# A change to a kernel

A Trainium2 kernel in Tile for eight cores. Each change is traced through the code before it is run; then its result is given, and at the end why.

## The inputs

From the reference program:

~~~python
D_MODEL = 1024
BATCH = 1
SEQ = 256
DEPTH = 1
GRID_W = 64
CTX_LEN = 256
HEAD_DIM = 64
RWKV_WIDTH = D_MODEL
RWKV_HEADS = RWKV_WIDTH // HEAD_DIM
DECAY_LORA = 64
ICLR_LORA = 64
GATE_LORA = 128
GN_EPS = 64e-5
NORM_EPS = 1e-12
CONV_WIDTH = D_MODEL
CONV_GROUPS = CONV_WIDTH // HEAD_DIM
CONV_K = 3
N_EXPERTS = 32
TOP_K = 4
D_FF = D_MODEL
SWIGLU_LIMIT = 7.0
SWIGLU_ALPHA = 1.702
MOE_BLOCK = 256
RMS_EPS = 1e-6
K_OFF = 0
V_OFF = K_OFF + RWKV_WIDTH
DECAY_OFF = V_OFF + RWKV_WIDTH
ICLR_OFF = DECAY_OFF + 2 * DECAY_LORA
STATE_COLS = ICLR_OFF + 2 * ICLR_LORA
R_OFF = STATE_COLS
GLORA_OFF = R_OFF + RWKV_WIDTH
SHIFT_COLS = GLORA_OFF + GATE_LORA
CONV_OFF = SHIFT_COLS
GATE_OFF = CONV_OFF + 3 * CONV_WIDTH
N_IN = GATE_OFF + 2 * D_MODEL
kernel_name = 'hybrid_rwkv7_shortconv_moe_diffusion_block'
~~~

The reference program's inputs, by name, type and shape, before any split over the cores:

~~~text
x: bfloat16 [1, 256, 1024]
c: bfloat16 [1, 1024]
ctx: bfloat16 [1, 256, 1024]
c_ctx: bfloat16 [1024]
w_ada: bfloat16 [1, 1024, 6144]
b_ada: bfloat16 [1, 6144]
norm_pre_mix: bfloat16 [1, 1024]
norm_post_mix: bfloat16 [1, 1024]
norm_pre_ffn: bfloat16 [1, 1024]
norm_post_ffn: bfloat16 [1, 1024]
w_in: bfloat16 [1, 1024, 8576]
mu_shift: bfloat16 [1, 3456]
w0: bfloat16 [1, 2, 1024]
w_decay_up: bfloat16 [1, 2, 64, 1024]
a0: bfloat16 [1, 2, 1024]
w_iclr_up: bfloat16 [1, 2, 64, 1024]
k_k: bfloat16 [1, 1024]
k_a: bfloat16 [1, 1024]
r_k: bfloat16 [1, 16, 64]
w_gate_up: bfloat16 [1, 128, 1024]
ln_x_w: bfloat16 [1, 1024]
ln_x_b: bfloat16 [1, 1024]
conv_w: bfloat16 [1, 3, 1024]
w_out: bfloat16 [1, 1024, 1024]
w_router: bfloat16 [1, 1024, 32]
b_router: bfloat16 [1, 32]
w_exp_in: bfloat16 [1, 32, 1024, 2048]
b_exp_in: bfloat16 [1, 32, 2048]
w_exp_out: bfloat16 [1, 32, 1024, 1024]
b_exp_out: bfloat16 [1, 32, 1024]
~~~

## The kernel

This version passes the check below. Parts that the changes do not touch are left out, as marked.

~~~python
import contextlib
import math
import numpy as np
import concourse.bass as bass
import concourse.tile as tile
from concourse import mybir
BF = mybir.dt.bfloat16
F16 = mybir.dt.float16
F32 = mybir.dt.float32
OP = mybir.AluOpType
AF = mybir.ActivationFunctionType
GROUPS = [list(range(8))]
CEXP = 0.5 * math.exp(-0.5)
LN16 = math.log(16.0)
LN32 = math.log(32.0)
NSLOT = 128
NPRE = 5
def input_shard_spec():
    a = ("core_a", "core_b", "hbm")
    return {
        "w_ada": (None, None, a), "b_ada": (None, a),
        "w_decay_up": (None, None, None, a), "w_iclr_up": (None, None, None, a),
        "w0": (None, None, a), "a0": (None, None, a),
        "k_k": (None, a), "k_a": (None, a), "r_k": (None, a, None),
        "w_gate_up": (None, None, a), "ln_x_w": (None, a), "ln_x_b": (None, a),
        "conv_w": (None, None, a), "w_out": (None, a, None),
        "w_exp_in": (None, a, None, None), "b_exp_in": (None, a, None),
        "w_exp_out": (None, a, None, None), "b_exp_out": (None, a, None),
    }
# ... lines 30 to 45 left out
C_ID, C_ST16, C_STR, C_INC, C_OFF, C_TRI, C_ONE, C_IOTA, C_BLK = 0, 1, 2, 4, 6, 16, 17, 18, 19
def _sel_table():
    t = np.zeros((128, 8), np.float32)
    p = np.arange(128)
    for j in range(4):
        t[:, j] = p % 4 == j
    t[:, 4] = p % 2 == 0
    t[:, 5] = p % 2 == 1
    t[:, 6] = p < 64
    t[:, 7] = p >= 64
    return t
def kernel(tc, ins, outs):
    nc = tc.nc
    V, S, G, T, SY = nc.vector, nc.scalar, nc.gpsimd, nc.tensor, nc.sync
# ... lines 60 to 64 left out
    def cost(eng, o, fast=False):
        n = 1
        for v in o.shape[1:]:
            n *= v
        load[eng] += 0.04 + n * 0.00086 if eng == "S" else 0.06 + n * (0.0006 if fast else 0.00105)
    def tt(eng, o, a, b, op):
        if eng is V:
            cost("V", o, True)
        return eng.tensor_tensor(out=o, in0=a, in1=b, op=op)
    def ts(eng, o, a, s1, op0, s2=None, op1=None):
        if eng is V:
            cost("V", o, True)
        if op1 is None:
            return eng.tensor_scalar(out=o, in0=a, scalar1=s1, scalar2=None, op0=op0)
        return eng.tensor_scalar(out=o, in0=a, scalar1=s1, scalar2=s2, op0=op0, op1=op1)
    def stt(o, a, s, b, op0, op1):
        cost("V", o)
        return V.scalar_tensor_tensor(out=o, in0=a, scalar=s, in1=b, op0=op0, op1=op1)
    def act(o, i, f, **k):
        cost("S", o)
        return S.activation(o, i, f, **k)
    def mm(o, l, r, start=True, stop=True, **k):
        return T.matmul(o, l, r, start=start, stop=stop, **k)
    def evac(o, i, scale=None):
        n = 1
        for v in o.shape[1:]:
            n *= v
        if load["S"] + n * 0.00086 <= load["V"] + n * 0.00105:
            cost("S", o)
            return S.activation(o, i, AF.Copy) if scale is None else act(o, i, AF.Copy, scale=scale)
        cost("V", o)
        return V.tensor_copy(o, i) if scale is None else V.tensor_scalar(out=o, in0=i, scalar1=scale, scalar2=None, op0=OP.mult)
    def rebalance():
        load["V"] = load["S"] = 0.0
    w1 = ins["w_exp_in"][0]
    w2 = ins["w_exp_out"][0]
    with tc.tile_pool(name="glob", bufs=1) as gp, tc.tile_pool(name="wexp", bufs=5) as wp:
        cst = gp.tile([128, 20, 128], F16, name="cst")
        ident = cst[:, C_ID, :]
        x2T = gp.tile([128, 8, 32], F32, name="x2T")
        g2n = gp.tile([128, 8], F32, name="g2n")
        h2all = gp.tile([128, 2, 1024], F16, name="h2all")
        gall = gp.tile([128, 2, 4], F32, name="gall")
        wchunks = {}
        def load_chunk(e, part):
            t = wp.tile([128, 8192], BF, name="wc", tag="wc")
            if part < 2:
                v = t[:].rearrange("p (k f) -> p k f", k=4)
                SY.dma_start(v, w1[e, part * 512:(part + 1) * 512, :].rearrange("(k p) f -> p k f", p=128))
            else:
                v = t[:].rearrange("p (k f) -> p k f", k=8)
                SY.dma_start(v, w2[e].rearrange("(k p) f -> p k f", p=128))
            wchunks[e, part] = v
        with contextlib.ExitStack() as mctx:
            mp = mctx.enter_context(tc.tile_pool(name="mix", bufs=1))
            pp = mctx.enter_context(tc.tile_pool(name="psm", bufs=8, space=bass.MemoryType.PSUM))
            mac = tc.tile_pool(name="mixa", bufs=1)
            ma = mac.__enter__()
            def bank(dt=F32):
                return pp.tile([128, 512 if dt == F32 else 1024], dt, name="bk", tag="bk")
            prm = mp.tile([128, 128], BF, name="prm")
            rows = {}
            nrow = [0]
            def prow(key, ap, n, eng):
                rows[key] = nrow[0]
                eng.dma_start(prm[nrow[0]:nrow[0] + n, :], ap)
                nrow[0] += n
# ... lines 132 to 135 left out
            wada = ma.tile([128, 8, 768], BF, name="wada", tag="big")
            xt = ma.tile([128, 4, 1024], BF, name="xt")
            xo = mp.tile([32, 1024], BF, name="xo")
            sel = mp.tile([128, 8], F32, name="sel")
# ... lines 140 to 142 left out
            def load_ada(q):
                SY.dma_start(wada[:, 4 * q:4 * q + 4, :],
                             ins["w_ada"][0, 512 * q:512 * q + 512, :].rearrange("(k p) f -> p k f", p=128))
# ... lines 146 to 162 left out
            CA = nrow[0]
            wz = {}
            wv = ins["w_in"][0].rearrange("(k p) f -> p k f", p=128)
            wdu = ma.tile([128, 128], BF, name="wdu")
            wiu = ma.tile([128, 128], BF, name="wiu")
            wgu = ma.tile([128, 128], BF, name="wgu")
            def load_z(nm):
                _, off, sh = [b for b in blocks if b[0] == nm][0]
                w = 256 if nm == "lwa" else 128
                t = wz[nm] if nm in wz else ma.tile([128, 8, w], BF, name="wz_" + nm)
                SY.dma_start(t[:], wv[:, :, bass.ds(off + pid * 128, 128)] if sh else wv[:, :, off:off + w])
                wz[nm] = t
            load_z("k")
            idb = mp.tile([128, 128], BF, name="idb")
            V.tensor_copy(idb[:], ident)
            pc = mp.tile([128, 128], F32, name="pc")
            def col(key, k=0, n=1):
                return pc[:, rows[key] + k:rows[key] + k + n]
            def pcols(a, b):
                pt = bank(BF)
                T.transpose(pt[:, :b], prm[:b, :], idb[:b, :b])
                V.tensor_copy(pc[:, a:b], pt[:, a:b])
            pcols(0, 16)
            sil = ma.tile([128, 8, 2], F16, name="sil")
            tnh = ma.tile([128, 16], F32, name="tnh")
# ... lines 188 to 194 left out
            modm = ma.tile([128, 6, 2], F32, name="modm")
# ... lines 196 to 198 left out
            moda = gp.tile([128, 8, 12], F32, name="moda")
# ... lines 200 to 203 left out
            gate_t = ma.tile([128, 8, 256], BF, name="wz_lwa")
# ... lines 205 to 222 left out
            NR = nrow[0]
            SY.dma_start(xo[:], ins["x"][0, bass.ds(pid * 32, 32), :])
            wo = mp.tile([128, 1024], BF, name="wo")
            SY.dma_start(wo[:], ins["w_out"][0])
            wr = mp.tile([128, 8, 32], BF, name="wr")
            G.dma_start(wr[:], ins["w_router"][0].rearrange("(k p) e -> p k e", p=128))
            br = mp.tile([1, 32], BF, name="br")
# ... lines 230 to 233 left out
            gs = mp.tile([128, 8, 2], F32, name="gs")
            for s_ in range(2):
                stt(gs[:, :, s_], mall[:, 8:16, s_], 1.0, col("npm", 0, 8), OP.add, OP.mult)
            nhalf = mp.tile([128, 8], F32, name="nhalf")
            V.memset(nhalf[:], -0.5)
            ss = mp.tile([128, 4], F32, name="ss")
            junk = ma.tile([128, 1024], F16, name="junk")
            rst = mp.tile([128, 4], F32, name="rst")
            dg = ma.tile([128, 4, 128], F16, name="dg")
# ... lines 243 to 248 left out
            hT = ma.tile([128, 8, 512], F16, name="hT")
# ... lines 250 to 255 left out
            def zblock(nm, n, w0=0):
                ps = bank()
                for k in range(8):
                    mm(ps[:, :n], wz[nm][:, k, w0:w0 + 128], hT[:, k, 512 - n:], k == 0, k == 7)
                return ps
            Dm = {}
            def shift_mats(nm):
                n = 256 if nm in ("r", "lg") else 512
                D = ma.tile([128, 7, 128], F16, name="D_" + nm)
                msc = ma.tile([128, 7], F32, name="msc_" + nm)
                ts(V, msc[:, 0:6], sel[:, 0:6], col("mu_" + nm), OP.mult)
                ts(V, msc[:, 6:7], col("mu_" + nm), -1.0, OP.mult, 1.0, OP.add)
                for j in range(7):
                    if j in (4, 5) and n == 256:
                        continue
                    ts(V, D[:, j, :], ident, msc[:, j:j + 1], OP.mult)
                Dm[nm] = D
            for nm in ("k", "lw", "la", "v", "r", "lg"):
                shift_mats(nm)
            def zraw(nm, n, w0=0, key=None):
                ps = zblock(nm, n, w0)
                z16 = ma.tile([128, 512], F16, name="z16", tag="z16", bufs=3)
                evac(z16[:, :n], ps[:, :n])
                return z16, n, key or nm
            def shift(zz):
                z16, n, nm = zz
                D = Dm[nm]
# ... lines 283 to 296 left out
            hw0 = mp.tile([128, 4], F32, name="hw0")
            ts(V, hw0[:, 0:2], col("w0", 0, 2), 0.5, OP.mult)
            ts(V, hw0[:, 2:4], col("a0", 0, 2), 0.5, OP.mult)
            cka = mp.tile([128, 1], F32, name="cka")
            ts(V, cka[:], col("k_a"), -1.0, OP.mult, 2.0, OP.add)
            bls = mp.tile([128, 2], F32, name="bls")
            V.memset(bls[:, 0:1], -LN16)
            V.memset(bls[:, 1:2], -LN32)
            b16 = mp.tile([128, 1], F32, name="b16")
            V.memset(b16[:], LN16)
            smask = ma.tile([128, 512], F32, name="smask")
# ... lines 308 to 310 left out
            for d in range(2):
                dl = ma.tile([128, 16], F32, name=f"dl{d}")
# ... lines 313 to 315 left out
            k16 = mp.tile([128, 512], F16, name="k16")
            v16 = mp.tile([128, 512], F16, name="v16")
            r16 = mp.tile([128, 256], F16, name="r16")
            la16 = ma.tile([128, 512], F16, name="la16")
            tl16 = ma.tile([128, 512], F16, name="tl16")
            sg16 = ma.tile([128, 256], F16, name="sg16")
            sel2 = sel[:, 6:8]
            scr = ma.tile([128, 6, 512], F32, name="scr", tag="big")
            ep = mp.tile([128, 2, 16], F32, name="ep")
            At, Bt, Kt, Rt, kd2, ex, tas = [], [], [], [], [], [], []
            def decay(d):
# ... lines 327 to 331 left out
                C = scr[:, 2 + d, :]
# ... lines 333 to 335 left out
                mc = ma.tile([128, 16], F32, name=f"mc{d}")
                lc = ma.tile([128, 16], F32, name=f"lc{d}")
# ... lines 338 to 342 left out
                eA = ma.tile([128, 512], F16, name=f"eA{d}")
                eB = ma.tile([128, 512], F16, name=f"eB{d}")
                eR = ma.tile([128, 256], F16, name=f"eR{d}")
# ... lines 346 to 363 left out
            def iclr(d):
                pa = bank()
                mm(pa[:], wiu[64 * d:64 * d + 64, :], la16[64 * d:64 * d + 64, :])
                ta = ma.tile([128, 512], F16, name=f"ta{d}")
                act(ta[:], pa[:], AF.Tanh, scale=0.5, bias=hw0[:, 2 + d:3 + d])
                kd = mp.tile([128, 512], F16, name=f"kd{d}")
                act(kd[:], ta[:], AF.Identity, scale=col("k_a"), bias=cka[:])
                tt(V, kd[:], kd[:], k16[:], OP.mult)
                tas.append(ta)
                kd2.append(kd)
# ... lines 374 to 379 left out
            ksq = ma.tile([128, 512], F32, name="ksq")
            act(ksq[:], psk[:], AF.Square, scale=col("k_k"))
            decay(0)
            kq = ma.tile([128, 512], F16, name="kq")
# ... lines 384 to 392 left out
            kn = mp.tile([128, 8], F32, name="kn")
# ... lines 394 to 400 left out
            kne = ma.tile([128, 8, 64], F16, name="kne")
# ... lines 402 to 405 left out
            kk16 = mp.tile([128, 512], F16, name="kk16")
# ... lines 407 to 409 left out
            for d in range(2):
                eA, eB, eR = ex[d]
                at = mp.tile([128, 512], F16, name=f"at{d}")
                bt = mp.tile([128, 512], F16, name=f"bt{d}")
                kt = mp.tile([128, 512], F16, name=f"kt{d}")
                rt = mp.tile([128, 256], F16, name=f"rt{d}")
# ... lines 416 to 426 left out
            g1n = mp.tile([128, 8], F32, name="g1n")
            tt(V, g1n[:], mall[:, 16:24, 0], col("npo", 0, 8), OP.mult)
            gs2 = mp.tile([128, 8], F32, name="gs2")
# ... lines 430 to 433 left out
            tga = ma.tile([128, 256], F16, name="tga")
            act(tga[:], psl[:, :256], AF.Tanh, scale=0.5)
            psl = zblock("gbr", 256)
            tgb = ma.tile([128, 256], F16, name="tgb")
            act(tgb[:], psl[:, :256], AF.Tanh, scale=0.5)
            psl = zblock("gc", 256)
            u16 = ma.tile([128, 256], F16, name="u16")
# ... lines 441 to 443 left out
            cv = mp.tile([128, 256], F16, name="cv")
# ... lines 445 to 452 left out
            gg = mp.tile([128, 256], F16, name="gg")
            stt(gg[:], tga[:], 1.0, psg[:, :256], OP.add, OP.mult)
            rkc = mp.tile([128, 1], F32, name="rkc")
            ts(V, rkc[:], col("r_k"), 0.25, OP.mult)
            rb = ma.tile([128, 256], F16, name="rb")
# ... lines 458 to 461 left out
            bvl = mp.tile([128, 256], F16, name="bvl")
# ... lines 463 to 465 left out
            ts(V, gg[:], gg[:], col("ln_x_w"), OP.mult)
            mac.__exit__(None, None, None)
            mb_ = mctx.enter_context(tc.tile_pool(name="mixb", bufs=1, reuse_waits="tile"))
            RHS = mb_.tile([128, 2, 2, 4, 128], F16, name="RHS")
            Btok = mb_.tile([128, 2, 4, 128], F16, name="Btok")
            Ktok = mb_.tile([128, 2, 4, 128], F16, name="Ktok")
            Vtok = mb_.tile([128, 4, 128], F16, name="Vtok")
# ... lines 473 to 487 left out
            nWZ = mb_.tile([128, 2, 2, 4, 128], F16, name="nWZ")
            PT = mb_.tile([128, 2, 2, 2, 128], F16, name="PT")
            QT = mb_.tile([128, 2, 2, 2, 128], F16, name="QT")
            GT = mb_.tile([128, 2, 2, 128], F16, name="GT")
            M16 = mb_.tile([128, 2, 16, 64], F16, name="M16")
            N16 = mb_.tile([128, 2, 16, 64], F16, name="N16")
            S0 = mb_.tile([128, 2, 16, 64], F16, name="S0")
            I4 = ident.unsqueeze(1).to_broadcast([128, 4, 128])
            sk = dict(skip_group_check=True)
            def cm(c0, d):
                return cst[:, c0 + d:c0 + d + 1, :].to_broadcast([128, 2, 128])
            def masked(o, ps, c0, flip=False):
                for d in range(2):
                    tt(V, o[:, d], ps[:, 256 * d:256 * d + 256].rearrange("p (i c) -> p i c", i=2), cm(c0, 1 - d if flip else d), OP.mult)
            def qn(ap4):
                return ap4.rearrange("p d i c -> p (d i c)")
            def q4(t, q):
                return t[:, q // 2, q % 2, :]
            units = {}
            def tl4(nm, ph, h, bufs=1):
                return mb_.tile([128, 2, 2, 128], F16, name=f"{nm}{h}{ph}", tag=f"{nm}{h}{ph}", bufs=bufs)
            def start_units(ph):
# ... lines 510 to 520 left out
                for h in range(2):
# ... lines 522 to 527 left out
                    X = tl4("X", ph, h, 2)
                    tt(G, X[:].rearrange("p d i c -> p (d i) c"), X1[:].rearrange("p d i c -> p (d i) c"), I4, OP.add)
                    us[h] = [Lm, X1, X, None, []]
                for h in range(2):
# ... lines 532 to 542 left out
                    Y = tl4("Y", ph, h, 2)
# ... lines 544 to 554 left out
            def level_e(ph, lv):
                for h in range(2):
                    u = units[ph][h]
                    psE = bank()
                    mm(psE[:].rearrange("p (q c) -> p q c", q=4), ident, I4, True, False, **sk)
                    for q in range(4):
                        mm(psE[:, 128 * q:128 * q + 128], q4(u[4][lv], q), q4(u[3], q), False, q == 3, **sk)
                    E = tl4("E", ph, h, 1)
                    evac(qn(E[:]), psE[:])
                    u.append(E)
            def level_xy(ph, lv):
                for h in range(2):
                    u = units[ph][h]
                    E = u.pop()
                    X = u[2]
# ... lines 570 to 582 left out
            def apply_t(ph):
                for h in range(2):
                    Y = units[ph][h][3]
                    psW = bank()
                    for q in range(4):
                        mm(psW[:, 128 * q:128 * q + 128], q4(Y, q), RHS[:, h, q // 2, 2 * ph + q % 2, :])
                    evac(nWZ[:, h, :, 2 * ph:2 * ph + 2, :], psW[:].rearrange("p (d i c) -> p d i c", d=2, i=2), -1.0)
            def pq(h):
                hs = slice(64 * h, 64 * h + 64)
                psP, psQ = bank(), bank()
                for q in range(4):
                    d, ii = q // 2, q % 2
                    sl = slice(256 + 128 * ii, 384 + 128 * ii)
                    rs = slice(128 * ii, 128 * ii + 128)
                    mm(psP[:, 128 * q:128 * q + 128], Bt[d][hs, sl], Rt[d][hs, rs])
                    mm(psQ[:, 128 * q:128 * q + 128], Kt[d][hs, sl], Rt[d][hs, rs])
                masked(PT[:, h], psP, C_INC)
                masked(QT[:, h], psQ, C_INC)
# ... lines 601 to 630 left out
            def gt():
                psG = bank()
                for d in range(2):
                    mm(psG[:, 256 * d:256 * d + 256], ident, Rt[d][:], d == 0, False, **sk)
                for h in range(2):
                    hs = slice(64 * h, 64 * h + 64)
                    for q in range(4):
                        d, ii = q // 2, q % 2
                        mm(psG[hs, 128 * q:128 * q + 128], nWZ[:, h, d, 2 + ii, 0:64], PT[:, h, d, ii, :], False, True, **sk)
                evac(GT[:].rearrange("p d i c -> p (d i c)"), psG[:])
# ... lines 641 to 672 left out
            def y_intra(h, ii):
                hs = slice(64 * h, 64 * h + 64)
                for d in range(2):
                    mm(pyv[h][:, ii, :], QT[:, h, d, ii, :], Vtok[:, 2 + ii, hs], d == 0 and ii == 0, False, **sk)
                    mm(pyv[h][:, ii, :], PT[:, h, d, ii, :], nWZ[:, h, d, 2 + ii, 64:128], False, False, **sk)
            def y_state(step):
                for d in range(2):
                    c = orders[d][step] - 8
                    ii, j = c // 4, c % 4
                    for h in range(2):
                        hs = slice(64 * h, 64 * h + 64)
                        mm(pyv[h][32 * j:32 * j + 32, ii, :], GT[hs, d, ii, 32 * j:32 * j + 32], S0[hs, d, 8 + c, :],
                           False, step == 15 and d == 1, tile_position=(64 * h, 32 * j), **sk)
# ... lines 686 to 695 left out
            bst = mb_.tile([128, 2, 2, 6], F32, name="bst")
            bag = mb_.tile([128, 2, 2, 2], F32, name="bag")
            rsd = mb_.tile([128, 2, 2], F32, name="rsd")
            yn = mb_.tile([128, 2, 128], F16, name="yn")
# ... lines 700 to 711 left out
            for ii in range(2):
                T.transpose(pyt[:, 128 * ii:128 * ii + 128], yn[:, ii, :], ident)
            mg = mb_.tile([128, 256], F16, name="mg")
            tt(V, mg[:], pyt[:, :256], gg[:], OP.mult)
            tt(V, mg[:], mg[:], cv[:], OP.add)
            mxs = mb_.tile([128, 8, 8, 32], F16, name="mxs")
            mxr = mb_.tile([128, 8, 256], F16, name="mxr")
            for dt in range(8):
                po = bank()
                mm(po[:, :256], wo[:, 128 * dt:128 * dt + 128], mg[:])
                evac(mxs[:, :, dt, :], po[:, :256].rearrange("p (s t) -> p s t", s=8), 0.5)
            with tc.collective(replica_groups=GROUPS, shared_outs=[mxr[:]], sems=1, stream="mix") as cc:
                cc.remote_dma_broadcast_einops(mxr[:], mxs[:].rearrange("p s d t -> p s (d t)"), remote_sem=cc.sems[0], rearrange="R p S f -> S p R f")
                cc.wait_inc(cc.sems[0], 16, acquire=[mxr[:]])
            xoT = mb_.tile([128, 8, 32], F32, name="xoT")
            px = bank(BF)
            for k in range(8):
                T.transpose(px[:, 32 * k:32 * k + 32], xo[:, 128 * k:128 * k + 128], idb[:32, :32])
            V.tensor_copy(xoT[:].rearrange("p k t -> p (k t)"), px[:, :256])
            onec = gp.tile([128, 1], F32, name="onec")
            V.memset(onec[:], 1.0)
            id32 = gp.tile([32, 32], F32, name="id32")
            V.tensor_copy(id32[:], cst[:32, C_ID, :32])
            nh1 = gp.tile([32, 1], F32, name="nh1")
            V.memset(nh1[:], -0.5)
            def colrms(pool, pbank, src, nm):
                sq = pool.tile([128, 8, 32], F32, name="sq" + nm)
                act(sq[:].rearrange("p k t -> p (k t)"), src, AF.Square)
                p1 = pbank()
                for k in range(8):
                    mm(p1[:32, 0:1], sq[:, k, :], onec[:], k == 0, k == 7)
                rr = pool.tile([32, 1], F32, name="rr" + nm)
                ts(V, rr[:], p1[:32, 0:1], 1.0 / 1024, OP.mult, 1e-6, OP.add)
                G.tensor_tensor(out=rr[:], in0=rr[:], in1=nh1[:], op=OP.pow)
                rx = pool.tile([32, 128], F32, name="rx" + nm)
                V.tensor_copy(rx[:], rr[:].to_broadcast([32, 128]))
                p2 = pbank()
                mm(p2[:, :32], rx[:], id32[:])
                rc = pool.tile([128, 32], F32, name="rc" + nm)
                V.tensor_copy(rc[:], p2[:, :32])
                return rc[:].unsqueeze(1).to_broadcast([128, 8, 32])
            def kb(ap):
                return ap.unsqueeze(2).to_broadcast([128, 8, 32])
            pmx = bank()
            for r in range(8):
                mm(pmx[:, :256], ident, mxr[:, r, :], r == 0, r == 7)
            pmv = pmx[:, :256].rearrange("p (k t) -> p k t", k=8)
            rb1 = colrms(mb_, bank, pmx[:, :256], "a")
            tt(V, x2T[:], pmv, rb1, OP.mult)
            tt(V, x2T[:], x2T[:], kb(g1n[:]), OP.mult)
            tt(V, x2T[:], x2T[:], xoT[:], OP.add)
            rb2 = colrms(mb_, bank, x2T[:].rearrange("p k t -> p (k t)"), "b")
            h2T = mb_.tile([128, 8, 32], F32, name="h2T")
            tt(V, h2T[:], x2T[:], rb2, OP.mult)
            tt(V, h2T[:], h2T[:], kb(gs2[:]), OP.mult)
            tt(V, h2T[:], h2T[:], kb(sh2), OP.add)
            h2h = mb_.tile([128, 8, 32], F16, name="h2h")
            V.tensor_copy(h2h[:], h2T[:])
            wr32 = mb_.tile([128, 8, 32], F32, name="wr32")
            V.tensor_copy(wr32[:], wr[:])
            br32 = mb_.tile([1, 32], F32, name="br32")
            V.tensor_copy(br32[:], br[:])
            on1 = mb_.tile([1, 16], F32, name="on1")
            V.memset(on1[:], 1.0)
            lg = mb_.tile([16, 2, 32], F32, name="lg")
# ... lines 777 to 782 left out
            mx8 = mb_.tile([16, 2, 8], F32, name="mx8")
            gte = mb_.tile([16, 2, 32], F32, name="gte")
            msk = mb_.tile([16, 2, 32], F32, name="msk")
            gsm = mb_.tile([16, 2], F32, name="gsm")
# ... lines 787 to 796 left out
            h2o = mb_.tile([16, 2, 1024], F16, name="h2o")
# ... lines 798 to 801 left out
            with tc.collective(replica_groups=GROUPS, shared_outs=[gall[:], h2all[:]], sems=2, stream="rt") as cc:
                cc.remote_dma_broadcast_einops(gall[:], gte[:], remote_sem=cc.sems[0], rearrange="R p c (S e) -> S (R p) c e")
                cc.remote_dma_broadcast_einops(h2all[:], h2o[:], remote_sem=cc.sems[1], repeat="R p c f -> S (R p) c f")
                cc.wait_inc(cc.sems[0], 16, acquire=[gall[:]])
                cc.wait_inc(cc.sems[1], 16, acquire=[h2all[:]])
        with tc.tile_pool(name="moe", bufs=1) as ep_, tc.tile_pool(name="pse", bufs=8, space=bass.MemoryType.PSUM) as pq:
            def bank2(dt=F32):
                return pq.tile([128, 512 if dt == F32 else 1024], dt, name="bq", tag="bq")
            bin_ = ep_.tile([1, 4, 2048], BF, name="bin_")
            S.dma_start(bin_[:], ins["b_exp_in"][:, :, :])
            bou = ep_.tile([4, 1024], BF, name="bou")
            S.dma_start(bou[:], ins["b_exp_out"][0])
            for e, p_ in order[NPRE:]:
                load_chunk(e, p_)
            ones1 = ep_.tile([1, NSLOT], BF, name="ones1")
            V.memset(ones1[:], 1.0)
            msk4 = ep_.tile([128, 2, 4], F16, name="msk4")
            ts(V, msk4[:], gall[:], 0.0, OP.is_gt)
            pp_ = bank2()
            mm(pp_[:, 0:4], cst[:, C_TRI, :], msk4[:, 0, :])
            mm(pp_[:, 4:8], cst[:, C_TRI, :], msk4[:, 1, :], True, False)
            mm(pp_[:, 4:8], cst[:, C_ONE, :], msk4[:, 0, :], False, True)
            pos = ep_.tile([128, 2, 4], F32, name="pos")
            stt(pos[:].rearrange("p c e -> p (c e)"), pp_[:, :8], 1.0, msk4[:].rearrange("p c e -> p (c e)"), OP.add, OP.mult)
            ts(V, pos[:], pos[:], -1.0, OP.add)
            Sel = ep_.tile([128, 2, 4, NSLOT], F16, name="Sel")
            SelG = ep_.tile([128, 2, 4, NSLOT], F16, name="SelG")
            SelT = ep_.tile([128, 4, 256], F16, name="SelT")
            iota = cst[:, C_IOTA, :]
            for e in range(4):
                for c in range(2):
                    ts(V, Sel[:, c, e, :], iota, pos[:, c, e:e + 1], OP.is_equal)
                    ts(V, SelG[:, c, e, :], iota, pos[:, c, e:e + 1], OP.is_equal, gall[:, c, e:e + 1], OP.mult)
            for e in range(4):
                pt_ = bank2(F16)
                for c in range(2):
                    T.transpose(pt_[:, 128 * c:128 * c + 128], SelG[:, c, e, :], ident)
                evac(SelT[:, e, :], pt_[:, :256])
            g16 = ep_.tile([128, 2, 4], F16, name="g16")
            V.tensor_copy(g16[:], gall[:])
            gT = ep_.tile([4, 256], F16, name="gT")
# ... lines 843 to 846 left out
            ye = ep_.tile([128, 4, 1024], F16, name="ye")
            for e in range(4):
                xe = ep_.tile([128, 8, NSLOT], F16, name="xe", tag="xe", bufs=2)
                for hf in range(2):
                    px_ = bank2()
                    for kk in range(4):
                        k = 4 * hf + kk
                        for c in range(2):
                            mm(px_[:, 128 * kk:128 * kk + 128], h2all[:, c, 128 * k:128 * k + 128], Sel[:, c, e, :], c == 0, c == 1)
                    evac(xe[:, 4 * hf:4 * hf + 4, :].rearrange("p k s -> p (k s)"), px_[:])
                ac = ep_.tile([128, 8, NSLOT], F16, name="ac", tag="ac", bufs=2)
                for hf in range(2):
                    pgu = [bank2(), bank2()]
                    for w in range(2):
                        for ff in range(4):
                            fo = 1024 * w + 512 * hf + 128 * ff
                            o = pgu[w][:, 128 * ff:128 * ff + 128]
                            mm(o, bin_[:, e, fo:fo + 128], ones1[:], True, False)
                            for k in range(8):
                                mm(o, wchunks[e, k // 4][:, k % 4, fo:fo + 128], xe[:, k, :], False, k == 7)
                    gt_ = ep_.tile([128, 512], F16, name="gt_", tag="gt_", bufs=2)
                    sg_ = ep_.tile([128, 512], F16, name="sg_", tag="sg_", bufs=2)
                    up_ = ep_.tile([128, 512], F16, name="up_", tag="up_", bufs=2)
                    ts(V, gt_[:], pgu[0][:], 7.0, OP.min)
                    act(sg_[:], gt_[:], AF.Tanh, scale=0.851)
                    ts(V, up_[:], pgu[1][:], 7.0, OP.min, -7.0, OP.max)
                    stt(up_[:], up_[:], 1.0, gt_[:], OP.add, OP.mult)
                    stt(ac[:, 4 * hf:4 * hf + 4, :].rearrange("p k s -> p (k s)"), sg_[:], 1.0, up_[:], OP.add, OP.mult)
                for n in range(2):
                    py_ = bank2()
                    for f in range(8):
                        mm(py_[:], ac[:, f, :], wchunks[e, 2][:, f, 512 * n:512 * n + 512], f == 0, f == 7)
                    evac(ye[:, e, 512 * n:512 * n + 512], py_[:], 0.5)
            fxs = ep_.tile([128, 8, 8, 32], F16, name="fxs")
            fxr = ep_.tile([128, 8, 256], F16, name="fxr")
            for dt in range(8):
                pf = bank2()
                for e in range(4):
                    mm(pf[:, :256], ye[:, e, 128 * dt:128 * dt + 128], SelT[:, e, :], e == 0, False)
                mm(pf[:, :256], bou[:, 128 * dt:128 * dt + 128], gT[:], False, True)
                for c in range(2):
                    evac(fxs[:, :, dt, :].rearrange("p s (q c) -> p s q c", c=2)[:, :, :, c],
                         pf[:, 128 * c:128 * c + 128].rearrange("p (s q) -> p s q", s=8))
            with tc.collective(replica_groups=GROUPS, shared_outs=[fxr[:]], sems=1, stream="ffn") as cc:
                cc.remote_dma_broadcast_einops(fxr[:], fxs[:].rearrange("p s d t -> p s (d t)"), remote_sem=cc.sems[0], rearrange="R p S f -> S p R f")
                cc.wait_inc(cc.sems[0], 16, acquire=[fxr[:]])
            pmx = bank2()
            for r in range(8):
                mm(pmx[:, :256], ident, fxr[:, r, :], r == 0, r == 7)
            rb3 = colrms(ep_, bank2, pmx[:, :256], "c")
            fo_ = ep_.tile([128, 8, 32], F32, name="fo_")
            tt(V, fo_[:], pmx[:, :256].rearrange("p (k t) -> p k t", k=8), rb3, OP.mult)
            tt(V, fo_[:], fo_[:], kb(g2n[:]), OP.mult)
            ob = ep_.tile([128, 8, 32], BF, name="ob")
            tt(V, ob[:], fo_[:], x2T[:], OP.add)
            idb2 = ep_.tile([128, 128], BF, name="idb2")
            V.tensor_copy(idb2[:], ident)
            oo = ep_.tile([16, 2, 1024], BF, name="oo")
# ... lines 905 to 909 left out
            oall = ep_.tile([128, 2, 1024], BF, name="oall")
            with tc.collective(replica_groups=GROUPS, shared_outs=[oall[:]], sems=1, stream="out") as cc:
                cc.remote_dma_broadcast_einops(oall[:], oo[:], remote_sem=cc.sems[0], repeat="R p c f -> S (R p) c f")
                cc.wait_inc(cc.sems[0], 16, acquire=[oall[:]])
            SY.dma_start(out[0].rearrange("(q c) d -> q c d", c=2), oall[:])
~~~

## The check

Each version is built for the chip and then run in the instruction-level simulator with its race detector on. The run must end, and the outputs must be finite and agree with the reference within bounds. A version can fail by a data race, a semaphore race, a deadlock, NaN or inf, wrong values, a read of memory that it has not written, or a refusal by the build. The simulator fills memory that was never written with NaN and refuses most reads of bytes that still belong to an earlier tile. Tile gives a tile its slot at its first write; tiles of one tag take their slots in the order in which the code first writes them, while other ready work may be reordered; a deadlock over slots is found when the kernel is built.

## Change 1, to the kernel above

~~~diff
--- before.py
+++ after.py
@@ -15,6 +15,7 @@
 LN32 = math.log(32.0)
 NSLOT = 128
 NPRE = 5
+NPRE2 = 4
 def input_shard_spec():
     a = ("core_a", "core_b", "hbm")
     return {
@@ -98,7 +99,7 @@
         load["V"] = load["S"] = 0.0
     w1 = ins["w_exp_in"][0]
     w2 = ins["w_exp_out"][0]
-    with tc.tile_pool(name="glob", bufs=1) as gp, tc.tile_pool(name="wexp", bufs=5) as wp:
+    with tc.tile_pool(name="glob", bufs=1) as gp, tc.tile_pool(name="wexp", bufs=NPRE) as wp, contextlib.ExitStack() as octx:
         cst = gp.tile([128, 20, 128], F16, name="cst")
         ident = cst[:, C_ID, :]
         x2T = gp.tile([128, 8, 32], F32, name="x2T")
@@ -106,8 +107,8 @@
         h2all = gp.tile([128, 2, 1024], F16, name="h2all")
         gall = gp.tile([128, 2, 4], F32, name="gall")
         wchunks = {}
-        def load_chunk(e, part):
-            t = wp.tile([128, 8192], BF, name="wc", tag="wc")
+        def load_chunk(e, part, wp_=None):
+            t = (wp_ or wp).tile([128, 8192], BF, name="wc", tag="wc")
             if part < 2:
                 v = t[:].rearrange("p (k f) -> p k f", k=4)
                 SY.dma_start(v, w1[e, part * 512:(part + 1) * 512, :].rearrange("(k p) f -> p k f", p=128))
@@ -465,7 +466,8 @@
             tt(V, cv[:], cv[:], bvl[:], OP.add)
             ts(V, gg[:], gg[:], col("ln_x_w"), OP.mult)
             mac.__exit__(None, None, None)
-            mb_ = mctx.enter_context(tc.tile_pool(name="mixb", bufs=1, reuse_waits="tile"))
+            mbc = tc.tile_pool(name="mixb", bufs=1, reuse_waits="tile")
+            mb_ = mbc.__enter__()
             RHS = mb_.tile([128, 2, 2, 4, 128], F16, name="RHS")
             Btok = mb_.tile([128, 2, 4, 128], F16, name="Btok")
             Ktok = mb_.tile([128, 2, 4, 128], F16, name="Ktok")
@@ -711,11 +713,16 @@
             pyt = bank(F16)
             for ii in range(2):
                 T.transpose(pyt[:, 128 * ii:128 * ii + 128], yn[:, ii, :], ident)
-            mg = mb_.tile([128, 256], F16, name="mg")
+            mg = mp.tile([128, 256], F16, name="mg")
             tt(V, mg[:], pyt[:, :256], gg[:], OP.mult)
             tt(V, mg[:], mg[:], cv[:], OP.add)
-            mxs = mb_.tile([128, 8, 8, 32], F16, name="mxs")
-            mxr = mb_.tile([128, 8, 256], F16, name="mxr")
+            mbc.__exit__(None, None, None)
+            md_ = mctx.enter_context(tc.tile_pool(name="mixc", bufs=1, reuse_waits="tile"))
+            wp2 = octx.enter_context(tc.tile_pool(name="wexp2", bufs=NPRE2, side="right", reuse_waits="tile"))
+            for e, p_ in order[NPRE:NPRE + NPRE2]:
+                load_chunk(e, p_, wp2)
+            mxs = md_.tile([128, 8, 8, 32], F16, name="mxs")
+            mxr = md_.tile([128, 8, 256], F16, name="mxr")
             for dt in range(8):
                 po = bank()
                 mm(po[:, :256], wo[:, 128 * dt:128 * dt + 128], mg[:])
@@ -723,7 +730,7 @@
             with tc.collective(replica_groups=GROUPS, shared_outs=[mxr[:]], sems=1, stream="mix") as cc:
                 cc.remote_dma_broadcast_einops(mxr[:], mxs[:].rearrange("p s d t -> p s (d t)"), remote_sem=cc.sems[0], rearrange="R p S f -> S p R f")
                 cc.wait_inc(cc.sems[0], 16, acquire=[mxr[:]])
-            xoT = mb_.tile([128, 8, 32], F32, name="xoT")
+            xoT = md_.tile([128, 8, 32], F32, name="xoT")
             px = bank(BF)
             for k in range(8):
                 T.transpose(px[:, 32 * k:32 * k + 32], xo[:, 128 * k:128 * k + 128], idb[:32, :32])
@@ -756,34 +763,34 @@
             for r in range(8):
                 mm(pmx[:, :256], ident, mxr[:, r, :], r == 0, r == 7)
             pmv = pmx[:, :256].rearrange("p (k t) -> p k t", k=8)
-            rb1 = colrms(mb_, bank, pmx[:, :256], "a")
+            rb1 = colrms(md_, bank, pmx[:, :256], "a")
             tt(V, x2T[:], pmv, rb1, OP.mult)
             tt(V, x2T[:], x2T[:], kb(g1n[:]), OP.mult)
             tt(V, x2T[:], x2T[:], xoT[:], OP.add)
-            rb2 = colrms(mb_, bank, x2T[:].rearrange("p k t -> p (k t)"), "b")
-            h2T = mb_.tile([128, 8, 32], F32, name="h2T")
+            rb2 = colrms(md_, bank, x2T[:].rearrange("p k t -> p (k t)"), "b")
+            h2T = md_.tile([128, 8, 32], F32, name="h2T")
             tt(V, h2T[:], x2T[:], rb2, OP.mult)
             tt(V, h2T[:], h2T[:], kb(gs2[:]), OP.mult)
             tt(V, h2T[:], h2T[:], kb(sh2), OP.add)
-            h2h = mb_.tile([128, 8, 32], F16, name="h2h")
+            h2h = md_.tile([128, 8, 32], F16, name="h2h")
             V.tensor_copy(h2h[:], h2T[:])
-            wr32 = mb_.tile([128, 8, 32], F32, name="wr32")
+            wr32 = md_.tile([128, 8, 32], F32, name="wr32")
             V.tensor_copy(wr32[:], wr[:])
-            br32 = mb_.tile([1, 32], F32, name="br32")
+            br32 = md_.tile([1, 32], F32, name="br32")
             V.tensor_copy(br32[:], br[:])
-            on1 = mb_.tile([1, 16], F32, name="on1")
+            on1 = md_.tile([1, 16], F32, name="on1")
             V.memset(on1[:], 1.0)
-            lg = mb_.tile([16, 2, 32], F32, name="lg")
+            lg = md_.tile([16, 2, 32], F32, name="lg")
             pl = bank()
             for c in range(2):
                 for k in range(8):
                     mm(pl[:16, 32 * c:32 * c + 32], h2T[:, k, c::2], wr32[:, k, :], k == 0, False)
                 mm(pl[:16, 32 * c:32 * c + 32], on1[:], br32[:], False, True)
             V.tensor_copy(lg[:].rearrange("p c e -> p (c e)"), pl[:16, :64])
-            mx8 = mb_.tile([16, 2, 8], F32, name="mx8")
-            gte = mb_.tile([16, 2, 32], F32, name="gte")
-            msk = mb_.tile([16, 2, 32], F32, name="msk")
-            gsm = mb_.tile([16, 2], F32, name="gsm")
+            mx8 = md_.tile([16, 2, 8], F32, name="mx8")
+            gte = md_.tile([16, 2, 32], F32, name="gte")
+            msk = md_.tile([16, 2, 32], F32, name="msk")
+            gsm = md_.tile([16, 2], F32, name="gsm")
             for c in range(2):
                 V.max(mx8[:, c, :], lg[:, c, :])
                 ts(V, gte[:, c, :], lg[:, c, :], mx8[:, c, 0:1], OP.subtract)
@@ -794,7 +801,7 @@
             V.reciprocal(gsm[:], gsm[:])
             tt(V, gte[:], gte[:], gsm[:].unsqueeze(2).to_broadcast([16, 2, 32]), OP.mult)
             ptk = [bank(F16), bank(F16)]
-            h2o = mb_.tile([16, 2, 1024], F16, name="h2o")
+            h2o = md_.tile([16, 2, 1024], F16, name="h2o")
             for c in range(2):
                 for k in range(8):
                     T.transpose(ptk[c][:16, 128 * k:128 * k + 128], h2h[:, k, c::2], ident)
@@ -804,39 +811,57 @@
                 cc.remote_dma_broadcast_einops(h2all[:], h2o[:], remote_sem=cc.sems[1], repeat="R p c f -> S (R p) c f")
                 cc.wait_inc(cc.sems[0], 16, acquire=[gall[:]])
                 cc.wait_inc(cc.sems[1], 16, acquire=[h2all[:]])
-        with tc.tile_pool(name="moe", bufs=1) as ep_, tc.tile_pool(name="pse", bufs=8, space=bass.MemoryType.PSUM) as pq:
+        with tc.tile_pool(name="moe", bufs=1, reuse_waits="tile") as ep_, tc.tile_pool(name="pse", bufs=1, space=bass.MemoryType.PSUM) as pq:
+            rebalance()
             def bank2(dt=F32):
-                return pq.tile([128, 512 if dt == F32 else 1024], dt, name="bq", tag="bq")
-            bin_ = ep_.tile([1, 4, 2048], BF, name="bin_")
-            S.dma_start(bin_[:], ins["b_exp_in"][:, :, :])
+                return pq.tile([128, 512 if dt == F32 else 1024], dt, name="bq", tag="bq", bufs=2)
+            pxt = [pq.tile([128, 512], F32, name=f"pxt{i}") for i in range(2)]
+            pgt = [pq.tile([128, 512], F32, name=f"pgt{i}") for i in range(4)]
+            for t_ in pxt + pgt:
+                V.memset(t_[:], 0.0)
+            binT = ep_.tile([128, 4, 128], BF, name="binT")
+            G.memset(binT[:], 0.0)
+            SY.dma_start(binT[:16], ins["b_exp_in"][0].rearrange("e (r p) -> r e p", p=128))
             bou = ep_.tile([4, 1024], BF, name="bou")
-            S.dma_start(bou[:], ins["b_exp_out"][0])
-            for e, p_ in order[NPRE:]:
+            SY.dma_start(bou[:], ins["b_exp_out"][0])
+            for e, p_ in order[NPRE + NPRE2:]:
                 load_chunk(e, p_)
-            ones1 = ep_.tile([1, NSLOT], BF, name="ones1")
-            V.memset(ones1[:], 1.0)
+            oneh = ep_.tile([128, 16, 128], BF, name="oneh")
+            G.tensor_copy(oneh[:], cst[:, C_ID, :16].unsqueeze(2).to_broadcast([128, 16, 128]))
             msk4 = ep_.tile([128, 2, 4], F16, name="msk4")
             ts(V, msk4[:], gall[:], 0.0, OP.is_gt)
             pp_ = bank2()
+            for c in range(2):
+                mm(pp_[:, 8:12], cst[:, C_ONE, :], msk4[:, c, :], c == 0, c == 1)
             mm(pp_[:, 0:4], cst[:, C_TRI, :], msk4[:, 0, :])
             mm(pp_[:, 4:8], cst[:, C_TRI, :], msk4[:, 1, :], True, False)
             mm(pp_[:, 4:8], cst[:, C_ONE, :], msk4[:, 0, :], False, True)
+            cnt = ep_.tile([1, 5], mybir.dt.int32, name="cnt")
+            ts(V, cnt[:, 0:4], pp_[0:1, 8:12], float(NSLOT), OP.min, 1.0, OP.max)
+            V.tensor_reduce(cnt[:, 4:5], pp_[0:1, 8:12], axis=mybir.AxisListType.X, op=OP.max)
+            _, nreg = nc.values_load_multi_w_load_instructions(cnt[0:1, 0:4], engines=[mybir.EngineType.PE], min_val=1, max_val=NSLOT)
+            for e in range(4):
+                T.move_shape([T.shape_register(2 * e), T.shape_register(2 * e + 1)], [[(1, nreg[e])], [(1, nreg[e]), (NSLOT, 4)]])
             pos = ep_.tile([128, 2, 4], F32, name="pos")
             stt(pos[:].rearrange("p c e -> p (c e)"), pp_[:, :8], 1.0, msk4[:].rearrange("p c e -> p (c e)"), OP.add, OP.mult)
             ts(V, pos[:], pos[:], -1.0, OP.add)
-            Sel = ep_.tile([128, 2, 4, NSLOT], F16, name="Sel")
-            SelG = ep_.tile([128, 2, 4, NSLOT], F16, name="SelG")
+            Sel = ep_.tile([128, 2, 4, NSLOT], BF, name="Sel")
             SelT = ep_.tile([128, 4, 256], F16, name="SelT")
             iota = cst[:, C_IOTA, :]
-            for e in range(4):
-                for c in range(2):
-                    ts(V, Sel[:, c, e, :], iota, pos[:, c, e:e + 1], OP.is_equal)
-                    ts(V, SelG[:, c, e, :], iota, pos[:, c, e:e + 1], OP.is_equal, gall[:, c, e:e + 1], OP.mult)
-            for e in range(4):
-                pt_ = bank2(F16)
-                for c in range(2):
-                    T.transpose(pt_[:, 128 * c:128 * c + 128], SelG[:, c, e, :], ident)
-                evac(SelT[:, e, :], pt_[:, :256])
+            def select(base, es):
+                sg = ep_.tile([128, 2, 4, NSLOT], F16, name="SelG", tag="SelG")
+                for e in es:
+                    for c in range(2):
+                        if base == 0:
+                            ts(V, Sel[:, c, e, :], iota, pos[:, c, e:e + 1], OP.is_equal)
+                        else:
+                            ts(V, Sel[:, c, e, :], iota, float(base), OP.add, pos[:, c, e:e + 1], OP.is_equal)
+                for e in es:
+                    pt_ = bank2(F16)
+                    for c in range(2):
+                        tt(G, sg[:, c, e, :], Sel[:, c, e, :], g16[:, c, e:e + 1].to_broadcast([128, NSLOT]), OP.mult)
+                        T.transpose(pt_[:, 128 * c:128 * c + 128], sg[:, c, e, :], ident)
+                    evac(SelT[:, e, :], pt_[:, :256])
             g16 = ep_.tile([128, 2, 4], F16, name="g16")
             V.tensor_copy(g16[:], gall[:])
             gT = ep_.tile([4, 256], F16, name="gT")
@@ -845,48 +870,92 @@
                 T.transpose(pg_[:4, 128 * c:128 * c + 128], g16[:, c, :], ident)
             V.tensor_copy(gT[:], pg_[:4, :256])
             ye = ep_.tile([128, 4, 1024], F16, name="ye")
-            for e in range(4):
-                xe = ep_.tile([128, 8, NSLOT], F16, name="xe", tag="xe", bufs=2)
+            xes = {}
+            def gather(e, dyn):
+                xe = ep_.tile([128, 8, NSLOT], BF, name="xe", tag="xe", bufs=2)
                 for hf in range(2):
-                    px_ = bank2()
                     for kk in range(4):
                         k = 4 * hf + kk
                         for c in range(2):
-                            mm(px_[:, 128 * kk:128 * kk + 128], h2all[:, c, 128 * k:128 * k + 128], Sel[:, c, e, :], c == 0, c == 1)
-                    evac(xe[:, 4 * hf:4 * hf + 4, :].rearrange("p k s -> p (k s)"), px_[:])
+                            o, r = pxt[hf][:, 128 * kk:128 * kk + 128], Sel[:, c, e, :]
+                            if dyn:
+                                sr = T.shape_register(2 * e)
+                                o, r = o.shape_from_register(sr), r.shape_from_register(sr)
+                            mm(o, h2all[:, c, 128 * k:128 * k + 128], r, c == 0, c == 1, **sk)
+                    evac(xe[:, 4 * hf:4 * hf + 4, :].rearrange("p k s -> p (k s)"), pxt[hf][:])
+                xes[e] = xe
+            def expert(e, dyn, nxt):
+                xe = xes[e]
                 ac = ep_.tile([128, 8, NSLOT], F16, name="ac", tag="ac", bufs=2)
                 for hf in range(2):
-                    pgu = [bank2(), bank2()]
                     for w in range(2):
+                        pg = pgt[2 * hf + w]
+                        qt = 2 * w + hf
+                        o, r = pg[:].rearrange("p (f s) -> p f s", f=4), oneh[:, 4 * qt:4 * qt + 4, :]
+                        if dyn:
+                            sr = T.shape_register(2 * e + 1)
+                            o, r = o.shape_from_register(sr), r.shape_from_register(sr)
+                        mm(o, binT[:, e, :], r, True, False, **sk)
                         for ff in range(4):
                             fo = 1024 * w + 512 * hf + 128 * ff
-                            o = pgu[w][:, 128 * ff:128 * ff + 128]
-                            mm(o, bin_[:, e, fo:fo + 128], ones1[:], True, False)
                             for k in range(8):
-                                mm(o, wchunks[e, k // 4][:, k % 4, fo:fo + 128], xe[:, k, :], False, k == 7)
+                                o, r = pg[:, 128 * ff:128 * ff + 128], xe[:, k, :]
+                                if dyn:
+                                    sr = T.shape_register(2 * e)
+                                    o, r = o.shape_from_register(sr), r.shape_from_register(sr)
+                                mm(o, wchunks[e, k // 4][:, k % 4, fo:fo + 128], r, False, k == 7, **sk)
                     gt_ = ep_.tile([128, 512], F16, name="gt_", tag="gt_", bufs=2)
                     sg_ = ep_.tile([128, 512], F16, name="sg_", tag="sg_", bufs=2)
                     up_ = ep_.tile([128, 512], F16, name="up_", tag="up_", bufs=2)
-                    ts(V, gt_[:], pgu[0][:], 7.0, OP.min)
+                    ts(V, gt_[:], pgt[2 * hf][:], 7.0, OP.min)
                     act(sg_[:], gt_[:], AF.Tanh, scale=0.851)
-                    ts(V, up_[:], pgu[1][:], 7.0, OP.min, -7.0, OP.max)
+                    ts(V, up_[:], pgt[2 * hf + 1][:], 7.0, OP.min, -7.0, OP.max)
                     stt(up_[:], up_[:], 1.0, gt_[:], OP.add, OP.mult)
                     stt(ac[:, 4 * hf:4 * hf + 4, :].rearrange("p k s -> p (k s)"), sg_[:], 1.0, up_[:], OP.add, OP.mult)
+                if nxt is not None:
+                    gather(nxt, dyn)
+                py2 = [bank2(), bank2()]
+                for fh in range(2):
+                    for n in range(2):
+                        for f in range(4 * fh, 4 * fh + 4):
+                            mm(py2[n][:], ac[:, f, :], wchunks[e, 2][:, f, 512 * n:512 * n + 512], f == 0, f == 7)
                 for n in range(2):
-                    py_ = bank2()
-                    for f in range(8):
-                        mm(py_[:], ac[:, f, :], wchunks[e, 2][:, f, 512 * n:512 * n + 512], f == 0, f == 7)
-                    evac(ye[:, e, 512 * n:512 * n + 512], py_[:], 0.5)
+                    evac(ye[:, e, 512 * n:512 * n + 512], py2[n][:], 0.5)
             fxs = ep_.tile([128, 8, 8, 32], F16, name="fxs")
             fxr = ep_.tile([128, 8, 256], F16, name="fxr")
+            fpt = ep_.tile([128, 8, 256], F16, name="fpt")
+            def slot_order(ap):
+                return ap.rearrange("p s (q c) -> p s q c", c=2)
+            select(0, range(4))
+            gather(0, True)
+            for e in range(4):
+                expert(e, True, e + 1 if e < 3 else None)
+                if e == 2:
+                    for dt in range(8):
+                        pf = bank2()
+                        for e2 in range(3):
+                            mm(pf[:, :256], ye[:, e2, 128 * dt:128 * dt + 128], SelT[:, e2, :], e2 == 0, False)
+                        mm(pf[:, :256], bou[:, 128 * dt:128 * dt + 128], gT[:], False, True)
+                        evac(fpt[:, dt, :], pf[:, :256])
             for dt in range(8):
                 pf = bank2()
+                mm(pf[:, :256], ident, fpt[:, dt, :], True, False)
+                mm(pf[:, :256], ye[:, 3, 128 * dt:128 * dt + 128], SelT[:, 3, :], False, True)
+                evac(slot_order(fxs[:, :, dt, :]), pf[:, :256].rearrange("p (c s q) -> p s q c", c=2, s=8))
+            cmax = nc.values_load(cnt[0:1, 4:5], min_val=0, max_val=256)
+            with tc.If(cmax > NSLOT):
+                select(NSLOT, range(4))
                 for e in range(4):
-                    mm(pf[:, :256], ye[:, e, 128 * dt:128 * dt + 128], SelT[:, e, :], e == 0, False)
-                mm(pf[:, :256], bou[:, 128 * dt:128 * dt + 128], gT[:], False, True)
-                for c in range(2):
-                    evac(fxs[:, :, dt, :].rearrange("p s (q c) -> p s q c", c=2)[:, :, :, c],
-                         pf[:, 128 * c:128 * c + 128].rearrange("p (s q) -> p s q", s=8))
+                    for p_ in range(3):
+                        load_chunk(e, p_)
+                    gather(e, False)
+                    expert(e, False, None)
+                for dt in range(8):
+                    pf = bank2()
+                    for e in range(4):
+                        mm(pf[:, :256], ye[:, e, 128 * dt:128 * dt + 128], SelT[:, e, :], e == 0, e == 3)
+                    o = slot_order(fxs[:, :, dt, :])
+                    tt(V, o, pf[:, :256].rearrange("p (c s q) -> p s q c", c=2, s=8), o, OP.add)
             with tc.collective(replica_groups=GROUPS, shared_outs=[fxr[:]], sems=1, stream="ffn") as cc:
                 cc.remote_dma_broadcast_einops(fxr[:], fxs[:].rearrange("p s d t -> p s (d t)"), remote_sem=cc.sems[0], rearrange="R p S f -> S p R f")
                 cc.wait_inc(cc.sems[0], 16, acquire=[fxr[:]])
~~~

### Trace

1. The hunks in order.
 - `NPRE2 = 4` is added. `wexp` is written with `bufs=NPRE` (5) and an ExitStack `octx` is opened.
 - `load_chunk` takes an optional pool.
 - `mixb` is opened by hand and `mg` moves to `mix`. `mixb` then closes, `mixc` opens, and `wexp2` (4 slots, `side="right"`) opens and takes `order[5:9]`.
 - `mxs` through `h2o` move to `mixc`.
 - The PSUM pool becomes `bq` x2, `pxt` x2 and `pgt` x4, with memsets. `bin_`/`ones1` become `binT`/`oneh`.
 - Counts go to `cnt`, then to PE shape registers. `Sel` becomes BF, and `SelG` is built in `select`.
 - `gather`/`expert` use dynamic shapes. `fpt` holds a partial output, and an `If` handles counts above 128.

2. Pool lifetimes. Is any `mixb` tile read after `mbc.__exit__`? The printed later readers use `mg` (now `mp`), `wo`, `xo`, `gs2`, `g1n` and `wr`, among others, all outside `mixb`. The PSUM tile `pyt` is read by `tt(V, mg[:], pyt[:, :256], gg[:], OP.mult)` before the exit. `colrms(md_, ...)` takes the new pool in both calls, and every former `mb_.tile` from `mxs` to `h2o` is renamed. Nothing is orphaned.

3. Weight chunks. Four experts times three parts is 12. Five go to `wp`, four to `wp2`, and `order[9:]` sends three to `wp`. Those three take slots of the first preloaded chunks and wait on SY for their readers. Could that starve an earlier need? The `binT` and `bou` DMAs need no slot of `wexp`, and those three chunks get theirs only after expert 0's matmuls have read the first ones, behind its bias matmul, so the first expert's bias does not stand behind the wait. The lines defining `order` are left out. In a walk that follows expert order, the first three slots free after expert 0 and nothing in expert 0 needs chunks 9 to 11. No cycle appears.

4. PSUM. `bq` 2 + `pxt` 2 + `pgt` 4 = 8 tiles of one 2 KiB bank each, and the page on PSUM gives 8. The largest simultaneous `bq` demand is `py2 = [bank2(), bank2()]`, two slots. The `gather(nxt, dyn)` before it writes `pxt`, not `bq`. `pp_` is last read by `pos` and `cnt`, before `select` is called. That fits.

5. Bias indices. `r` in `"e (r p) -> r e p"` is `fo // 128` = 8w + 4hf + ff. `qt = 2 * w + hf` selects `oneh` rows 4qt to 4qt+3, which is 8w + 4hf + ff. At w=0, hf=0 these are rows 0..3; at w=1, hf=1 they are 12..15. `oneh[p, r, s]` is 1 where p equals r, from the identity's first 16 columns, so the product is `binT[r, e, :]`. Partitions 16..127 hold zeros from `G.memset(binT[:], 0.0)`. Values agree with the old bias rows.

6. Accumulate flags. The bias matmul has start True over n columns of each 128-column block, and the eight k matmuls add on those same n columns. The Trainium skill's PSUM page says a starting matmul clears the written bits of the whole bank. Does that hurt `gather`? Block kk=1 with c=0 clears the bits of kk=0, but block 0 has already had c=1 and takes no more writes. Data is untouched by a clear. Safe.

7. Dynamic columns past n. `evac` reads the full `pxt[hf][:]`, of which only n columns per block are written. The rest is zero from `V.memset(t_[:], 0.0)` or finite data of an earlier expert. `pgt` is the same. Those slots pass through finite clamps into `ye`, and `SelT` is zero there because no position equals that slot. The `min 128, max 1` on `cnt` keeps n in 1..128. No NaN follows.

8. Counts. `pp_[:, 8:12]` receives the all-ones matrix times both mask halves, so partition 0 holds totals. The groups at 8:12, 0:4 and 4:8 run one after another on TensorE, and each is closed before the next start. `cnt` is written in both halves before either load reads it.

9. `select` and `g16`. `g16` is written after the function is defined but before `select(0, range(4))` is called. GpSimd operands in `tt(G, sg...)` are SBUF only. `Sel` holds 0 or 1, exact in BF, and multiplied by `g16` gives F16 for the transpose into an F16 bank. Legal.

10. Output order. The old code sent column 128c + 16s + q to `[s, q, c]`. The new `"p (c s q) -> p s q c"` with s=8 maps the same way. `fpt` sums experts 0..2 plus the output bias, and the last loop brings it into PSUM through an identity matmul and adds expert 3. Each term appears once.

11. The `If`. It needs a count above 128. Inside, each `load_chunk` rebinds `wchunks`, the shapes are static, and the result is added to `fxs` without the bias a second time. Its SelT holds only positions from 128 up. The logic closes.

12. SBUF in the expert phase. Does `wexp2`, kept open by `octx`, fit beside `moe`? In bytes per partition:
 - `wexp` 5 x 16384 = 81920; `wexp2` 4 x 16384 = 65536.
 - `glob`, printed tiles: `cst` 5120, `x2T` 1024, `h2all` 4096, `moda` 384, `g2n`, `gall`, `id32`, `onec` and `nh1` 200; 10824.
 - `moe`, first part: `binT` 1024, `bou` 2048, `oneh` 4096, `Sel` 2048, `SelT` 2048, `SelG` 2048, `gT` 512, small tiles 84; 13908.
 - `moe`, loop: `ye` 8192, `xe` 4096, `ac` 4096, `gt_`/`sg_`/`up_` 6144; 22528.
 - `moe`, end: `fxs`, `fxr`, `fpt` 12288; `colrms` 1668; `fo_` 1024, `ob` 512, `idb2` 256, `oo` 4096, `oall` 4096; 23940.
 `moe` is 60376. The total is 81920 + 65536 + 10824 + 60376 = 218656.

13. The limit. The Trainium skill's SBUF page gives 224 KiB active and about 208 KiB usable once the 16 KiB descriptor scratch is reserved, which is 212992 bytes. The sum is 5664 above that, though below 229376. Could tiles share bytes? Every `moe` tile has its own name, so its own tag, and the pool is the sum of its tags. Could `mix` or `mixc` matter? They have closed. The kernel still issues `G.dma_start(wr[:], ...)`, which uses the scratch. Only a smaller reservation than the stated one would let it fit.

14. The earlier phase. `glob` 10824, `wexp` 81920, `wexp2` 65536, printed `mix` near 21000 and `mixc` near 20000 give about 199000, so that phase fits on the printed lines. The overflow is in `moe` alone. The passing version held about 64 KiB less there.

15. Weighing. Steps 2 to 11 show an ordered and index-correct rewrite. The one place that does not close is the space in step 12, met when the kernel is built and on every schedule if the stated reservation holds. The forecast is a refusal for lack of SBUF. The doubt is whether the full 16 KiB is held back in this build.

Verdict before the run: the build refuses it (chance of passing: 42 in 100).

### Result

The version was refused by the build.

~~~text
ValueError: Not enough space for pool "moe" with 59.03125 kb per partition, max_allocated=0 in MemoryType.SB. There was 53.21875 kb per partition left
Pool allocated at kernel.py:910
~~~

## Trying a fix

Steps 12 and 13 found it: `moe` asks for 59.03125 kb, 72 bytes above the traced 60376, and 53.21875 kb is left beside `wexp2`. A repair must save 5952 bytes: `fpt` can live in `fxs`, and `oo` can follow `fxs` in one slot.

~~~diff
--- before.py
+++ after.py
@@ -922,7 +922,6 @@
                 for n in range(2):
                     evac(ye[:, e, 512 * n:512 * n + 512], py2[n][:], 0.5)
-            fxs = ep_.tile([128, 8, 8, 32], F16, name="fxs")
+            fxs = ep_.tile([128, 8, 8, 32], F16, name="fxs", tag="fxs")
             fxr = ep_.tile([128, 8, 256], F16, name="fxr")
-            fpt = ep_.tile([128, 8, 256], F16, name="fpt")
             def slot_order(ap):
                 return ap.rearrange("p s (q c) -> p s q c", c=2)
@@ -937,10 +936,10 @@
                             mm(pf[:, :256], ye[:, e2, 128 * dt:128 * dt + 128], SelT[:, e2, :], e2 == 0, False)
                         mm(pf[:, :256], bou[:, 128 * dt:128 * dt + 128], gT[:], False, True)
-                        evac(fpt[:, dt, :], pf[:, :256])
+                        evac(slot_order(fxs[:, :, dt, :]), pf[:, :256].rearrange("p (c s q) -> p s q c", c=2, s=8))
             for dt in range(8):
                 pf = bank2()
-                mm(pf[:, :256], ident, fpt[:, dt, :], True, False)
-                mm(pf[:, :256], ye[:, 3, 128 * dt:128 * dt + 128], SelT[:, 3, :], False, True)
-                evac(slot_order(fxs[:, :, dt, :]), pf[:, :256].rearrange("p (c s q) -> p s q c", c=2, s=8))
+                mm(pf[:, :256], ye[:, 3, 128 * dt:128 * dt + 128], SelT[:, 3, :])
+                o = slot_order(fxs[:, :, dt, :])
+                tt(V, o, pf[:, :256].rearrange("p (c s q) -> p s q c", c=2, s=8), o, OP.add)
             cmax = nc.values_load(cnt[0:1, 4:5], min_val=0, max_val=256)
             with tc.If(cmax > NSLOT):
@@ -971,5 +970,5 @@
             idb2 = ep_.tile([128, 128], BF, name="idb2")
             V.tensor_copy(idb2[:], ident)
-            oo = ep_.tile([16, 2, 1024], BF, name="oo")
+            oo = ep_.tile([16, 2, 1024], BF, name="oo", tag="fxs")
             for c in range(2):
                 pt_ = bank2(BF)
~~~

Dropping `fpt` and sharing the `fxs` slot save 8192 bytes, so `moe` becomes 52256 bytes, 51.03125 kb, against 53.21875 kb left. The partial sum is still rounded to F16 once before expert 3 is added. The first write of `oo` waits for the send that reads `fxs`; no peer needs `oo` for that send. The main risk is a second fault in the untested dynamic shapes, counts or `If`, which the space refusal hid. Chance of passing: 77 in 100.

The patched version passed the check.

The patched version passes, so the space refusal is gone; it was not run on a chip. Whether a count above 128 ever entered the `If` is not shown. The patch cures the fault and keeps `wexp2` and the early partial sum. It trades the identity matmul for a Vector add and makes `oo` wait for the `fxs` send. Each hunk group saves 4096 bytes, so neither alone suffices. By the code, `oo` could instead have shared the slot of `oneh`, of the same 4096 bytes.

## Why change 1 failed

The build's own space count decides, and the SBUF page's 208 KiB usable agrees with it: each tag costs the bytes of its largest tile times its `bufs` for the pool's whole life, even where two tiles never live together. Before the change no `wexp2` stayed open by `octx` beside `moe`, which left 65536 bytes more, although `moe` was then larger, about 67780 bytes with `bin_` at 16384. No program was built from the failing version.

The trace in hindsight. Steps 12 and 13 decided it. The traced excess was 5664 bytes and the real one 5952. Of the gap, 72 is `moe` tiles of 4 to 20 bytes rounded up to 32; the other 216 lies outside `moe`, of which rounding `onec` and `nh1` in `glob` gives 56. Step 14 is false where it says "The passing version held about 64 KiB less there": the whole phase held about 58132 bytes less, since `bin_` went and other tiles came. Step 3 leaned on the left-out `order`. The doubt whether the full 16 KiB is held back is settled: 208 KiB fits the message. The refusal said nothing about steps 4 to 11. The patched version passes with that code, except for the `fpt` path of step 10, which it replaces.

To carry over. When a change keeps a pool open into a later phase, add all pools open in that phase, in bytes per partition, against the usable 208 KiB. Count each tag separately, at its largest tile rounded up to a multiple of 32 bytes and times its `bufs`, even where tiles never live together.
